# A change to a kernel

A Trainium2 kernel in raw Bass. Each change is traced through the code before it is run; then its result is given, and at the end why.

## The inputs

From the reference program:

~~~python
D_MODEL = 1024
BATCH = 1
SEQ = 512
DEPTH = 1
CONV_WIDTH = D_MODEL // 2
CONV_K = 3
GLA_HEADS = 4
GLA_DV = (D_MODEL // 2) // GLA_HEADS
GLA_DK = GLA_DV // 2
GLA_K = GLA_HEADS * GLA_DK
GLA_V = GLA_HEADS * GLA_DV
GLA_GATE_RANK = 16
GLA_TAU = 16.0
GLA_CHUNK = 64
MIX_WIDTH = CONV_WIDTH + GLA_V
IN_COLS = 3 * CONV_WIDTH + 2 * GLA_K + 2 * GLA_V + GLA_GATE_RANK
PEER_HEADS = 8
PEER_N_KEYS = 128
PEER_N_EXPERTS = PEER_N_KEYS * PEER_N_KEYS
PEER_TOPK = 16
PEER_QDIM = 256
PEER_HALF = PEER_QDIM // 2
PEER_BLOCK = 128
LN_EPS = 1e-5
RMS_EPS = 1e-6
kernel_name = "hybrid_conv_gla_peer_deepnorm_adaln"
_drawn_inputs = setup_inputs
def setup_inputs(seed: int = 0) -> dict:
    key = jax.random.key(seed)
    ks = jax.random.split(key, 20)
    beta = (8.0 * DEPTH) ** -0.25
    f32 = jnp.float32
    nrm = lambda k, shape, s: (jax.random.normal(k, shape, f32) * s)
    return {
        "x": nrm(ks[0], (BATCH, SEQ, D_MODEL), 1.0),
        "c": nrm(ks[1], (BATCH, D_MODEL), 1.0),
        "w_mod": nrm(ks[2], (D_MODEL, 6 * D_MODEL), 0.5 * D_MODEL ** -0.5),
        "b_mod": nrm(ks[3], (6 * D_MODEL,), 0.02),
        "w_in": nrm(ks[4], (D_MODEL, IN_COLS), D_MODEL ** -0.5),
        "conv_w": nrm(ks[5], (CONV_K, CONV_WIDTH), CONV_K ** -0.5),
        "gla_gate_up": nrm(ks[6], (GLA_GATE_RANK, GLA_K), GLA_GATE_RANK ** -0.5),
        "gla_gate_bias": nrm(ks[7], (GLA_K,), 0.1),
        "gla_norm_g": 1.0 + nrm(ks[8], (GLA_V,), 0.02),
        "w_out": nrm(ks[9], (MIX_WIDTH, D_MODEL), beta * MIX_WIDTH ** -0.5),
        "ln1_g": 1.0 + nrm(ks[10], (D_MODEL,), 0.02),
        "ln1_b": nrm(ks[11], (D_MODEL,), 0.02),
        "peer_wq": nrm(ks[12], (D_MODEL, PEER_HEADS * PEER_QDIM), D_MODEL ** -0.5),
        "peer_subkeys": nrm(ks[13], (PEER_HEADS, 2, PEER_N_KEYS, PEER_HALF), PEER_HALF ** -0.5),
        "peer_u": nrm(ks[14], (PEER_N_EXPERTS, D_MODEL), D_MODEL ** -0.5),
        "peer_v": nrm(ks[15], (PEER_N_EXPERTS, D_MODEL), beta),
        "ln2_g": 1.0 + nrm(ks[16], (D_MODEL,), 0.02),
        "ln2_b": nrm(ks[17], (D_MODEL,), 0.02),
    }
def setup_inputs(seed=0):
    import zlib
    import numpy as np
    out = dict(_drawn_inputs(seed))
    spreads = {}
    factors = {'gla_norm_g': 3.039, 'ln2_g': 2.868, 'ln2_b': 2.874}
    for name, (base, spread) in spreads.items():
        noise = np.random.default_rng([zlib.crc32(name.encode()), seed]).standard_normal(out[name].shape)
        drawn = base * np.exp(spread * noise) if base else spread * noise
        out[name] = __import__('jax').numpy.asarray(drawn.astype(out[name].dtype))
    for name, factor in factors.items():
        out[name] = (out[name] * factor).astype(out[name].dtype)
    return out
~~~

## The kernel

This version passes the check below. Parts that the changes do not touch are left out, as marked.

~~~python
from contextlib import ExitStack
import concourse.bass as bass
from concourse import mybir
F32 = mybir.dt.float32
U32 = mybir.dt.uint32
ALU = mybir.AluOpType
ACT = mybir.ActivationFunctionType
P = 128
LN_EPS = 1e-5
RMS_EPS = 1e-6
GLA_TAU = 16.0
CHUNK = 64
TOPK = 16
RING = 8
STEP = 2
LOWEST = -3.0e38
def build(nc, x, c, w_mod, b_mod, w_in, conv_w, gla_gate_up, gla_gate_bias, gla_norm_g, w_out,
          ln1_g, ln1_b, peer_wq, peer_subkeys, peer_u, peer_v, ln2_g, ln2_b, out):
    _, SEQ, D = x.shape
    KC = D // P
    NB = SEQ // P
    CW = conv_w.shape[1]
    CC = CW // P
    RANK, GK = gla_gate_up.shape
    GV = gla_norm_g.shape[0]
    GH = GV // P
    GP = GK // P
    DK = GK // GH
    NCH = SEQ // CHUNK
    HEADS, _, NKEYS, HALF = peer_subkeys.shape
    QD = 2 * HALF
    NG = HEADS * NB
    ALPHA = 2.0 ** 0.25
    assert NB == 4 and HALF == P and NKEYS == P
    ctx = ExitStack()
    with ctx:
        def sb(name, shape, dt=F32):
            return ctx.enter_context(nc.sbuf_tensor(name, shape, dt))
        def psum(name):
            return ctx.enter_context(nc.psum_tensor(name, [P, 1024], F32))
        def sem(name):
            return ctx.enter_context(nc.semaphore(name))
        u_ring = sb("u_ring", [P, RING, D])
        v_ring = sb("v_ring", [P, RING, D])
        x_sb = sb("x_sb", [P, NB, D])
# ... lines 46 to 48 left out
        rows = sb("rows", [P, 6 * D])
        mid = sb("mid", [P, 6656])
        gx = sb("gx", [P, 3 * 1024])
        wq_sb = sb("wq_sb", [P, KC, QD])
# ... lines 53 to 68 left out
        k_ = mid[:, 1024:2048].rearrange("p (c t) -> p c t", c=GP)
        v_ = mid[:, 2048:4096].rearrange("p (b e) -> p b e", b=NB)
        r_ = mid[:, 4096:6144].rearrange("p (h t) -> p h t", h=GH)
        glr = mid[0:RANK, 6144:6656]
        gx0, gx1, gx2 = (gx[:, 1024 * i:1024 * (i + 1)] for i in range(3))
        restart = misc[:, SEQ:2 * SEQ]
# ... lines 75 to 78 left out
        sq = gx1.rearrange("p (i t) -> p i t", i=2)
        rms = gx2.rearrange("p (i t) -> p i t", i=2)
        diag = mid[:, 0:2048].rearrange("p (s t) -> p s t", s=TOPK)
        ln_t = mid[:, 2048:3072]
        fold_tmp = mixT[:, KC - 2:KC, :].rearrange("p k t -> p (k t)")
        qT = mid[:, 4096:5120].rearrange("p (a t) -> p a t", a=2)
        sk_sb = misc[:, 0:2 * HALF].rearrange("p (a n) -> p a n", a=2)
        skT = misc[:, 2 * HALF:4 * HALF].rearrange("p (a n) -> p a n", a=2)
# ... lines 87 to 125 left out
        idx = sb("idx", [P, NB, TOPK], U32)
        mod_cols = rows[:, 0:2 * D]
        lng, lnb = rows[:, 0:D], rows[:, D:2 * D]
# ... lines 129 to 131 left out
        yps = [pa, pb]
        sps = [pd[:, 512 * i:512 * i + 256].rearrange("p (a n) -> p a n", a=2) for i in range(2)]
        s_par = sem("params_landed")
        s_bmod = sem("b_mod_landed")
# ... lines 136 to 139 left out
        s_ln2r = sem("ln2_rows_landed")
        s_wo = sem("w_out_landed")
        s_wq = sem("wq_landed")
        s_u = [sem(f"u_landed{i}") for i in range(RING)]
        s_v = [sem(f"v_landed{i}") for i in range(RING)]
        s_out = sem("out_stored")
        s_const = sem("constants_made")
        s_zero = sem("rows_zeroed")
# ... lines 148 to 177 left out
        s_x1 = sem("x1_ready")
        s_wop = sem("w_out_product_in_psum")
        s_lv = sem("ln_variance_ready")
        s_ls = sem("ln_std_ready")
        s_lnz = sem("w_out_product_read")
        s_h2 = sem("h2_ready")
        s_tp = sem("h2_transposed")
        s_tpe = sem("h2T_ready")
# ... lines 186 to 188 left out
        s_qe = sem("query_ready")
# ... lines 190 to 193 left out
        s_idx = sem("idx_ready")
        s_dot = sem("dot_done")
# ... lines 196 to 198 left out
        s_vu = sem("v_rows_used")
        s_yr = sem("y_read")
        s_fin = sem("result_ready")
        WT = 256
# ... lines 203 to 225 left out
        before = [max((m for m in range(j) if job_bank[m] == job_bank[j]), default=None) for j in range(len(jobs))]
        first_job = [min(j for j, job in enumerate(jobs) if job[0] == n) for n in range(len(tiles))]
        last_job = [max(j for j, job in enumerate(jobs) if job[0] == n) for n in range(len(tiles))]
        MT = 3 * KC
        def mod_tile(i):
            return (i, 0) if i < KC else ((i - KC) // 2, 2 * D * (1 + (i - KC) % 2))
        block = ctx.enter_context(nc.Block())
        @block.sync
        def _(sp):
            sp.dma_start(prow[0:8, :], c.rearrange("a (k p) -> (a k) p", p=P)).then_inc(s_par, 16)
            sp.dma_start(prow[8:10, :], gla_gate_bias.rearrange("(k p) -> k p", p=P)).then_inc(s_par, 16)
            sp.dma_start(prow[10:14, :], gla_norm_g.rearrange("(k p) -> k p", p=P)).then_inc(s_par, 16)
            sp.dma_start(prow[14:26, :], conv_w.rearrange("j (k p) -> (j k) p", p=P)).then_inc(s_par, 16)
            sp.wait_ge(s_zero, 1)
            sp.dma_start(rows[0:1, :], b_mod.rearrange("(a n) -> a n", a=1)).then_inc(s_bmod, 16)
            def load_mod(i):
                k, col = mod_tile(i)
                if i >= 4:
                    sp.wait_ge(s_mu, i - 3)
                sp.dma_start(m_ring[:, i % 4, :], w_mod[k * P:(k + 1) * P, col:col + 2 * D]).then_inc(s_m[i % 4], 16)
            def load_win(n):
                if n >= 4:
                    sp.wait_ge(s_job, last_job[n - 4] + 1)
                col = WT * tiles[n]
                width = min(WT, w_in.shape[1] - col)
                sp.dma_start(w_ring[:, n % 4, :, 0:width],
                             w_in[:, col:col + width].rearrange("(k p) c -> p k c", p=P)).then_inc(s_w[n % 4], 16)
            for i in range(4):
                load_mod(i)
            sp.dma_start(x_sb[:, :, :], x[0].rearrange("(b p) d -> p b d", p=P)).then_inc(s_x, 16)
            for i in range(4, KC):
                load_mod(i)
            sp.dma_start(gate_up[:, :], gla_gate_up).then_inc(s_wq, 16)
# ... lines 259 to 261 left out
            for n in range(4, len(tiles)):
# ... lines 263 to 267 left out
                if n == 7:
                    sp.wait_ge(s_mce, 1)
                    sp.dma_start(lng, ln1_g.partition_broadcast(P)).then_inc(s_lnr, 16)
                    sp.dma_start(lnb, ln1_b.partition_broadcast(P)).then_inc(s_lnr, 16)
                if n == 9:
                    sp.wait_ge(s_mu, MT)
                    sp.dma_start(wout[:, :, :], w_out.rearrange("(k p) n -> p k n", p=P)).then_inc(s_wo, 16)
            sp.wait_ge(s_o, GH)
            sp.dma_start(wq_sb[:, :, :], peer_wq[:, 0:QD].rearrange("(k p) c -> p k c", p=P)).then_inc(s_wq, 16)
            sp.dma_start(sk_sb, peer_subkeys[0].rearrange("a n d -> n a d")).then_inc(s_wq, 16)
            sp.wait_ge(s_x1, NB)
            sp.dma_start(lng, ln2_g.partition_broadcast(P)).then_inc(s_ln2r, 16)
            sp.dma_start(lnb, ln2_b.partition_broadcast(P)).then_inc(s_ln2r, 16)
            with sp.Fori(1, HEADS) as h:
                sp.wait_ge(s_ske, h)
                sp.dma_start(wq_sb[:, :, :], peer_wq[:, bass.ds(h * QD, QD)].rearrange("(k p) c -> p k c", p=P)).then_inc(s_wq, 16)
                sp.dma_start(sk_sb, peer_subkeys[bass.ds(h, 1)].rearrange("o a n d -> n (o a) d")).then_inc(s_wq, 16)
            for b in range(NB):
                sp.wait_ge(s_fin, b + 1)
                sp.dma_start(out[0, b * P:(b + 1) * P, :], x_sb[:, b, :]).then_inc(s_out, 16)
            sp.wait_ge(s_out, 16 * NB)
        @block.gpsimd
        def _(pool):
            nc.gpsimd.memset(rows[:, :], 0.0).then_inc(s_zero, 1)
            nc.gpsimd.memset(ident[:, :], 0.0)
            nc.gpsimd.memset(ones[:, :], 1.0)
            nc.gpsimd.memset(causal[:, :], 1.0)
            nc.gpsimd.memset(restart, 1.0)
            nc.gpsimd.iota(seq16[:, :], [[1, TOPK]], base=0, channel_multiplier=0,
                           allow_small_or_imprecise_dtypes=True)
            pool.drain()
            nc.gpsimd.affine_select(out=ident[:, :], in_=ident[:, :], compare_op=ALU.not_equal, fill=1.0,
                                    base=0, pattern=[[-1, P]], channel_multiplier=1)
            nc.gpsimd.affine_select(out=causal[:, :], in_=causal[:, :], compare_op=ALU.is_ge, fill=0.0,
                                    base=0, pattern=[[1, P]], channel_multiplier=-1)
            nc.gpsimd.memset(restart.rearrange("p (n t) -> p n t", t=CHUNK)[:, :, 0:1], 0.0)
            pool.drain()
            nc.gpsimd.memset(causal[0:CHUNK, CHUNK:P], 0.0).then_inc(s_const, 1)
            def gather(ring, table, idx_col, landed):
                pool.indirect_dma_start(ring, None, table[:, :],
                                        bass.IndirectOffsetOnAxis(ap=idx_col, axis=0)).then_inc(landed, 16)
            def slot(h, b, g, u=True, v=True):
                first = isinstance(g, int) and g < 2
                if u:
                    pool.wait_ge(s_idx, g + 1)
                    pool.nop(nofuse=True)
                for s in range(TOPK):
                    if u and s % STEP == 0 and not (g is 0 and s < RING):
                        pool.wait_ge(s_dot, 16 * g + s + STEP - RING)
                        pool.nop(nofuse=True)
                    if u:
                        gather(u_ring[:, s % RING, :], peer_u, idx[:, b, s:s + 1], s_u[s % RING])
                    if v and s == 0 and first:
                        pool.wait_ge(s_wop, NB)
                        pool.nop(nofuse=True)
                    if v and s % STEP == 0 and not (first and s < RING):
                        pool.wait_ge(s_vu, 16 * (g - 1) + s + STEP - RING)
                        pool.nop(nofuse=True)
                    if v:
                        gather(v_ring[:, s % RING, :], peer_v, idx[:, (b - 1) % NB, s:s + 1], s_v[s % RING])
            def times(dst, a, b):
                return nc.gpsimd.tensor_tensor(dst, a, b, ALU.mult)
            def plus(dst, a, b):
                return nc.gpsimd.tensor_tensor(dst, a, b, ALU.add)
            pool.wait_ge(s_rbe, 8)
            pool.wait_ge(s_lnr, 32)
            times(fold_tmp, lnb, scale2)
            pool.drain()
            plus(shift2, shift2, fold_tmp)
            times(scale2, scale2, lng).then_inc(s_fold, 1)
            pool.wait_ge(s_wo, 16)
            for k in range(KC):
                times(wout[:, k, :], wout[:, k, :], gate1).then_inc(s_wg, 1)
            def x1(b):
                pool.wait_ge(s_h2, b + 1)
                times(x_sb[:, b, :], x_sb[:, b, :], lng)
                pool.drain()
                plus(x_sb[:, b, :], x_sb[:, b, :], lnb).then_inc(s_x1, 1)
            x1(0)
            x1(1)
            for b in range(NB):
                slot(0, b, b, v=b > 0)
                if b < 2:
                    x1(b + 2)
            with pool.Fori(1, HEADS) as h:
                for b in range(NB):
                    slot(h, b, h * NB + b)
            slot(HEADS, 0, NG, u=False)
        @block.scalar
        def _(act):
            def copy(dst, src):
                return nc.scalar.activation(dst, src, ACT.Copy)
            act.wait_ge(s_colps, 1)
            copy(pcol[:, 0:26], bank[6][:, 0:26])
# ... lines 362 to 373 left out
            def mod_rows():
                for j in range(8):
                    act.wait_ge(s_rb, j + 1)
                    plus = 0.0 if j // 2 == 1 else 1.0
                    nc.scalar.activation(rows[:, 2 * D + 512 * j:2 * D + 512 * (j + 1)], bank[6 + j % 2],
                                         ACT.Identity, bias=plus).then_inc(s_rbe, 1)
            def gate_logs():
                zz = gx0.rearrange("p (c t) -> p c t", c=GP)
                for i in range(GP):
                    act.wait_ge(s_z, i + 1)
                    nc.scalar.activation(zz[:, i, :], bank[4 + i], ACT.Identity, bias=pcol[:, 8 + i:9 + i])
                act.drain()
                nc.scalar.activation(gx1, gx0, ACT.Abs)
                act.drain()
                nc.scalar.activation(gx1, gx1, ACT.Exp, scale=-1.0)
                act.drain()
                nc.scalar.activation(gx1, gx1, ACT.Ln, bias=1.0).then_inc(s_gs, 1)
            def gate_exps():
                act.wait_ge(s_gv, 1)
                nc.scalar.activation(gx0, gx1, ACT.Exp, scale=1.0 / GLA_TAU).then_inc(s_gs, 1)
                act.wait_ge(s_gv, 2)
                nc.scalar.activation(gx2, gx2, ACT.Exp, scale=1.0 / GLA_TAU).then_inc(s_gs, 1)
                nc.scalar.activation(gx1, gx1, ACT.Exp, scale=-1.0 / GLA_TAU).then_inc(s_gs, 1)
# ... lines 397 to 413 left out
            def square(hd):
                act.wait_ge(s_o, hd + 1)
                nc.scalar.activation(sq[:, hd % 2, :], bank[4 + hd % 2], ACT.Square).then_inc(s_sq, 1)
            def root(hd):
                act.wait_ge(s_msv, hd + 1)
                nc.scalar.activation(rms[:, hd % 2, :], rms[:, hd % 2, :], ACT.Sqrt).then_inc(s_rt, 1)
# ... lines 420 to 441 left out
            root(3)
            def ln_root(n):
                act.wait_ge(s_lv, n)
                nc.scalar.activation(std, mv[:, 1:2], ACT.Sqrt).then_inc(s_ls, 1)
            def copy_subkeys(h):
                act.wait_ge(s_skp, h + 1)
                copy(skT[:, :, :].rearrange("p a n -> p (a n)"), pc[:, 0:2 * NKEYS]).then_inc(s_ske, 1)
            def turned(b):
                act.wait_ge(s_tp, b + 1)
                copy(hT[:, :, b * P:(b + 1) * P],
                     pc[:, :].rearrange("p (k t) -> p k t", k=KC)).then_inc(s_tpe, 1)
            def query(b):
                act.wait_ge(s_qp, b + 1)
                copy(qT[:, :, b * P:(b + 1) * P],
                     pc[:, :].rearrange("p (a t) -> p a t", a=2)[:, :, 0:P]).then_inc(s_qe, 1)
            def softmax_top(g, par):
                act.wait_ge(s_top, g + 1)
                nc.scalar.activation(expo[:, par, :], top[:, par, :], ACT.Exp, bias=ntop[:, par, :],
                                     accum_out=esum[:, par, :]).then_inc(s_exp, 1)
            def slot(h, b, g, more=True, first=False):
                if first:
                    ln_root(2)
                    turned(1)
                    ln_root(3)
                    query(1)
                if more:
                    softmax_top(g + 1, (b + 1) % 2)
                if first:
                    turned(2)
                    ln_root(4)
                    query(2)
                    turned(3)
                    query(3)
                act.wait_ge(s_dot, 16 * g + 16)
                nc.scalar.activation(act_[:, b % 2, :], dots[:, b % 2, :], ACT.Gelu).then_inc(s_gel, 1)
                act.wait_ge(s_coef, g + 1)
                for s in range(TOPK):
                    if not first:
                        act.wait_ge(s_vu, 16 * (g - 1) + s + 1)
                    nc.scalar.activation(diag[:, s, :], ident[:, :], ACT.Copy,
                                         scale=coef[:, b % 2, s:s + 1]).then_inc(s_diag, 1)
            def next_head(h):
                act.wait_ge(s_qp, NB + h)
                copy(qT[:, :, :].rearrange("p a t -> p (a t)"), pc[:, :]).then_inc(s_qe, 1)
                copy_subkeys(h)
            ln_root(1)
            copy_subkeys(0)
            turned(0)
            query(0)
            softmax_top(0, 0)
            for b in range(NB):
                slot(0, b, b, first=b == 0)
                if b == 1:
                    next_head(1)
            with act.Fori(1, HEADS - 1) as h:
                for b in range(NB):
                    slot(h, b, h * NB + b)
                    if b == 1:
                        next_head(h + 1)
            for b in range(NB):
                slot(HEADS - 1, b, NG - NB + b, more=b < NB - 1)
                if b > 0:
                    ln_root(NB + b)
            ln_root(2 * NB)
        @block.vector
        def _(dve):
            dve.wait_ge(s_col, 1)
            dve.wait_ge(s_bmod, 16)
            for i in range(MT):
                k, col = mod_tile(i)
                dve.wait_ge(s_m[i % 4], 16 * (i // 4 + 1))
                acc = rows[:, col:col + 2 * D]
                nc.vector.scalar_tensor_tensor(out=acc, in0=m_ring[:, i % 4, :], scalar=siluc[:, k:k + 1],
                                               in1=acc, op0=ALU.mult, op1=ALU.add).then_inc(s_mu, 1)
# ... lines 516 to 538 left out
            def conv_job(j):
                _, kind, i = jobs[j]
                dve.wait_ge(s_job, j + 1)
                src = bank[job_bank[j]]
                if kind == "ch":
                    at_cc = next(m for m, job in enumerate(jobs) if job[1:] == ("cc", i))
                    dve.wait_ge(s_ja, read_by[at_cc][1])
                    nc.vector.tensor_tensor(uconv[:, i, :], src, cgate[:, i, :], ALU.mult).then_inc(s_jv, 1)
                    return
                y = mixT[:, i, :]
                tap = [pcol[:, 14 + CC * t + i:15 + CC * t + i] for t in range(3)]
                dve.drain()
                nc.vector.tensor_scalar(y, uconv[:, i, :], tap[2], None, ALU.mult)
                dve.drain()
                for back in (1, 2):
                    nc.vector.scalar_tensor_tensor(out=y[:, back:SEQ], in0=uconv[:, i, 0:SEQ - back],
                                                   scalar=tap[2 - back], in1=y[:, back:SEQ],
                                                   op0=ALU.mult, op1=ALU.add)
                    dve.drain()
                nc.vector.tensor_tensor(y, y, src, ALU.mult).then_inc(s_jv, 1)
            ebt = gx0.rearrange("p (c t) -> p c t", c=GP)
            def states(i):
                dve.wait_ge(s_kv, i + 1)
                kv = pb[:, :].rearrange("p (o n e) -> p n o e", o=2, e=P)
                nc.vector.tensor_copy(state[i][:, 0, :], kv[:, 0, 0, :])
                dve.drain()
                for n in range(1, NCH - 1):
                    last = nc.vector.scalar_tensor_tensor(
                        out=state[i][:, n, :], in0=state[i][:, n - 1, :],
                        scalar=ebt[:, i, CHUNK * n + CHUNK - 1:CHUNK * (n + 1)], in1=kv[:, n // 2, n % 2, :],
                        op0=ALU.mult, op1=ALU.add)
                    dve.drain() if n < NCH - 2 else last.then_inc(s_st, 1)
            def mask(hd):
                dve.wait_ge(s_at, hd + 1)
                if hd >= 2:
                    dve.wait_ge(s_o, hd - 1)
                keep = causal[:, :].bitcast(U32).unsqueeze(1).to_broadcast((P, NB, P))
                nc.vector.copy_predicated(attn[:, hd % 2], keep,
                                          bank[6 + hd % 2].rearrange("p (b t) -> p b t", b=NB)).then_inc(s_am, 1)
            def normalise(hd):
                dve.wait_ge(s_ms, hd + 1)
                nc.vector.tensor_scalar(rms[:, hd % 2, :], bank[2 + hd % 2], 1.0 / P, RMS_EPS,
                                        ALU.mult, ALU.add).then_inc(s_msv, 1)
                dve.wait_ge(s_rt, hd + 1)
                nc.vector.reciprocal(rms[:, hd % 2, :], rms[:, hd % 2, :])
                dve.drain()
                y = mixT[:, CC + hd, :]
                nc.vector.tensor_tensor(y, bank[4 + hd % 2], rms[:, hd % 2, :], ALU.mult)
                dve.drain()
                nc.vector.scalar_tensor_tensor(out=y, in0=y, scalar=pcol[:, 10 + hd:11 + hd], in1=r_[:, hd, :],
                                               op0=ALU.mult, op1=ALU.mult).then_inc(s_mix, 1)
# ... lines 590 to 604 left out
            normalise(3)
            for j in range(conv + 8, conv + 12):
                conv_job(j)
            def standardise(n, dst):
                for i in range(2):
                    nc.vector.bn_stats(stats[:, i, :], ln_t[:, 512 * i:512 * (i + 1)])
                dve.drain()
                nc.vector.bn_aggr(mv, stats)
                dve.drain()
                nc.vector.tensor_scalar(mv[:, 1:2], mv[:, 1:2], LN_EPS, None, ALU.add).then_inc(s_lv, 1)
                dve.wait_ge(s_ls, n)
                nc.vector.reciprocal(rstd, std)
                dve.drain()
                nc.vector.tensor_scalar(dst, ln_t, mv[:, 0:1], rstd, ALU.subtract, ALU.mult)
                dve.drain()
            def front(b):
                dve.wait_ge(s_wop, b + 1)
                nc.vector.scalar_tensor_tensor(out=ln_t, in0=x_sb[:, b, :], scalar=ALPHA, in1=yps[(b + 1) % 2][:, :],
                                               op0=ALU.mult, op1=ALU.add).then_inc(s_lnz, 1)
                dve.drain()
                standardise(b + 1, x_sb[:, b, :])
                nc.vector.tensor_tensor(h2[:, b, :], x_sb[:, b, :], scale2, ALU.mult)
                dve.drain()
                nc.vector.tensor_tensor(h2[:, b, :], h2[:, b, :], shift2, ALU.add).then_inc(s_h2, 1)
            def top16(values, best_, where, rest_):
                nc.vector.max(best_[:, 0:8], values)
                dve.drain()
                nc.vector.max_index(where[:, 0:8], best_[:, 0:8], values)
                last = nc.vector.match_replace(out=rest_, in_to_replace=best_[:, 0:8], in_values=values,
                                               imm_value=LOWEST)
                dve.drain()
                nc.vector.max(best_[:, 8:16], rest_)
                dve.drain()
                nc.vector.max_index(where[:, 8:16], best_[:, 8:16], rest_)
                return last
            def select(g, b):
                par = b % 2
                dve.wait_ge(s_sc, g + 1)
                dve.nop(nofuse=True)
                for p in range(2):
                    last = top16(sps[par][:, p, :], best[:, p, :], besti[:, p, :], rest[:, p, :])
                last.then_inc(s_scr, 1)
                dve.drain()
                nc.vector.tensor_tensor(cand, best[:, 0, :].unsqueeze(2).to_broadcast((P, TOPK, TOPK)),
                                        best[:, 1, :].unsqueeze(1).to_broadcast((P, TOPK, TOPK)), ALU.add)
                nc.vector.tensor_copy(bestf, besti)
                dve.drain()
                top16(cand.rearrange("p a b -> p (a b)"), top[:, par, :], pos, cand2.rearrange("p a b -> p (a b)"))
                nc.vector.tensor_scalar(ntop[:, par, :], top[:, par, 0:1], -1.0, None, ALU.mult).then_inc(s_top, 1)
                dve.drain()
                nc.vector.tensor_scalar(part[:, :, 0], pos, 4, None, ALU.logical_shift_right)
                nc.vector.tensor_scalar(part[:, :, 1], pos, TOPK - 1, None, ALU.bitwise_and)
                dve.drain()
                nc.vector.tensor_copy(partf, part)
                dve.drain()
                whole = (P, TOPK, 2, TOPK)
                nc.vector.tensor_tensor(pick, seq16[:, :].unsqueeze(1).unsqueeze(1).to_broadcast(whole),
                                        partf.unsqueeze(3).to_broadcast(whole), ALU.is_equal)
                dve.drain()
                nc.vector.tensor_tensor(pick, pick, bestf.unsqueeze(1).to_broadcast(whole), ALU.mult)
                dve.drain()
                nc.vector.tensor_reduce(keys, pick, mybir.AxisListType.X, ALU.add)
                dve.drain()
                nc.vector.scalar_tensor_tensor(out=idx[:, b, :], in0=keys[:, :, 0], scalar=float(NKEYS),
                                               in1=keys[:, :, 1], op0=ALU.mult, op1=ALU.add).then_inc(s_idx, 1)
                dve.drain()
            def add_y(g, b, into_new):
                dve.wait_ge(s_vu, 16 * g + 16)
                y = yps[b % 2][:, :]
                if into_new:
                    nc.vector.tensor_copy(yacc[:, b, :], y).then_inc(s_yr, 1)
                else:
                    nc.vector.tensor_tensor(yacc[:, b, :], yacc[:, b, :], y, ALU.add).then_inc(s_yr, 1)
            def dot(b, g, s):
                dve.wait_ge(s_u[s % RING], 16 * (2 * g + s // RING + 1))
                row = u_ring[:, s % RING, :]
                nc.vector.tensor_tensor_reduce(out=row, in0=row, in1=h2[:, b, :], scale=1.0, scalar=0.0,
                                               op0=ALU.mult, op1=ALU.add,
                                               accum_out=dots[:, b % 2, s:s + 1]).then_inc(s_dot, 1)
            def weights(b, g):
                dve.wait_ge(s_exp, g + 1)
                nc.vector.reciprocal(rsum, esum[:, b % 2, :])
                dve.drain()
                dve.wait_ge(s_gel, g + 1)
                nc.vector.scalar_tensor_tensor(out=coef[:, b % 2, :], in0=act_[:, b % 2, :], scalar=rsum,
                                               in1=expo[:, b % 2, :], op0=ALU.mult, op1=ALU.mult).then_inc(s_coef, 1)
            def slot(h, b, g, more=True):
                if more:
                    select(g + 1, (b + 1) % NB)
                for s in range(TOPK):
                    dot(b, g, s)
                weights(b, g)
            def finish(b):
                dve.wait_ge(s_x1, b + 1)
                dve.drain()
                nc.vector.tensor_tensor(ln_t, yacc[:, b, :], gate2, ALU.mult)
                dve.drain()
                nc.vector.scalar_tensor_tensor(out=ln_t, in0=x_sb[:, b, :], scalar=ALPHA, in1=ln_t,
                                               op0=ALU.mult, op1=ALU.add)
                dve.drain()
                standardise(NB + b + 1, ln_t)
                nc.vector.tensor_tensor(ln_t, ln_t, lng, ALU.mult)
                dve.drain()
                nc.vector.tensor_tensor(x_sb[:, b, :], ln_t, lnb, ALU.add).then_inc(s_fin, 1)
            front(0)
            dve.drain()
            select(0, 0)
            front(1)
            for s in range(RING):
                dot(0, 0, s)
            front(2)
            for s in range(RING, TOPK):
                dot(0, 0, s)
            select(1, 1)
            front(3)
            weights(0, 0)
            for b in range(1, NB):
                slot(0, b, b)
                add_y(b - 1, b - 1, True)
            nc.vector.memset(yacc[:, NB - 1, :], 0.0)
            dve.drain()
            with dve.Fori(1, HEADS - 1) as h:
                for b in range(NB):
                    g = h * NB + b
                    slot(h, b, g)
                    add_y(g - 1, (b - 1) % NB, False)
            dve.wait_ge(s_ln2r, 32)
            for b in range(NB):
                g = NG - NB + b
# ... lines 734 to 740 left out
        def _(pe):
# ... lines 742 to 757 left out
            def mod_rows():
                pe.wait_ge(s_mu, MT)
                for j in range(8):
                    if j >= 2:
                        pe.wait_ge(s_rbe, j - 1)
                    nc.tensor.matmul(bank[6 + j % 2], ones[:, :], rows[:, 2 * D + 512 * j:2 * D + 512 * (j + 1)],
                                     start=True, stop=True).then_inc(s_rb, 1)
            def gates():
                pe.wait_ge(s_wq, 16)
                pe.wait_ge(s_ja, 1)
                for i in range(GP):
                    nc.tensor.matmul(bank[4 + i], gate_up[:, i * P:(i + 1) * P], glr, start=True,
                                     stop=True).then_inc(s_z, 1)
            def project(j):
                n, kind, i = jobs[j]
# ... lines 773 to 793 left out
            def turn_keys():
                pe.wait_ge(s_gv, 3)
                kl = gx2.rearrange("p (c t) -> p c t", c=GP)
                for i in range(GP):
                    for b in range(NB):
                        mm = nc.tensor.transpose(bank[4 + i][:, b * P:(b + 1) * P], kl[:, i, b * P:(b + 1) * P],
                                                 ident[:, :])
                    mm.then_inc(s_klp, 1)
# ... lines 802 to 818 left out
            def scores_of(hd):
                i, lo = hd // 2, DK * (hd % 2)
                if hd >= 2:
                    pe.wait_ge(s_am, hd - 1)
                for b in range(NB):
                    mm = nc.tensor.matmul(bank[6 + hd % 2][:, b * P:(b + 1) * P],
                                          k_[lo:lo + DK, i, b * P:(b + 1) * P],
                                          q_[lo:lo + DK, i, b * P:(b + 1) * P], start=True, stop=True)
                mm.then_inc(s_at, 1)
# ... lines 828 to 844 left out
            def mean_square(hd):
                pe.wait_ge(s_sq, hd + 1)
                if hd < 2:
                    pe.wait_ge(s_st, GP)
                else:
                    pe.wait_ge(s_msv, hd - 1)
                nc.tensor.matmul(bank[2 + hd % 2], ones[:, :], sq[:, hd % 2, :], start=True, stop=True).then_inc(s_ms, 1)
            for j in range(n_attn):
                project(j)
# ... lines 854 to 882 left out
            for j in range(conv + 8, conv + 12):
                project(j)
            def scores(g, b):
                if not (isinstance(g, int) and g < 2):
                    pe.wait_ge(s_scr, g - 1)
                for p in range(2):
                    mm = nc.tensor.matmul(sps[b % 2][:, p, :], qT[:, p, b * P:(b + 1) * P], skT[:, p, :],
                                          start=True, stop=True)
                mm.then_inc(s_sc, 1)
            def subkeys(h):
                pe.wait_ge(s_wq, 16 * (2 * h + 3))
                for p in range(2):
                    mm = nc.tensor.transpose(pc[:, NKEYS * p:NKEYS * (p + 1)], sk_sb[:, p, :], ident[:, :])
                mm.then_inc(s_skp, 1)
            def mix(b, halves=(0, 1)):
                if b >= 2:
                    pe.wait_ge(s_lnz, b - 1)
                for half in halves:
                    for n, k in enumerate([*range(CC, KC), *range(CC)]):
                        if b == 0 and half == 0 and n == 0:
                            pe.wait_ge(s_mix, GH)
                            pe.wait_ge(s_jv, counts["v"] - 2)
                        if b == 0 and half == 0 and n == KC - 2:
                            pe.wait_ge(s_jv, counts["v"])
                        if b == 0 and half == 0:
                            pe.wait_ge(s_wg, k + 1)
                        mm = nc.tensor.matmul(yps[(b + 1) % 2][:, 512 * half:512 * (half + 1)], mixT[:, k, b * P:(b + 1) * P],
                                              wout[:, k, 512 * half:512 * (half + 1)], start=n == 0, stop=n == KC - 1)
                if 1 in halves:
                    mm.then_inc(s_wop, 1)
            def front(b):
                pe.wait_ge(s_h2, b + 1)
                if b > 0:
                    pe.wait_ge(s_qe, b)
                for k in range(KC):
                    mm = nc.tensor.transpose(pc[:, k * P:(k + 1) * P], h2[:, b, k * P:(k + 1) * P], ident[:, :])
                mm.then_inc(s_tp, 1)
                pe.wait_ge(s_tpe, b + 1)
                for p in range(2):
                    for k in range(KC):
                        mm = nc.tensor.matmul(pc[:, 512 * p:512 * p + P], wq_sb[:, k, p * P:(p + 1) * P],
                                              hT[:, k, b * P:(b + 1) * P], start=k == 0, stop=k == KC - 1)
                mm.then_inc(s_qp, 1)
                pe.wait_ge(s_qe, b + 1)
                scores(b, b)
            def next_query(h, p):
                if p == 0:
                    pe.wait_ge(s_wq, 16 * (2 * h + 3))
                    pe.wait_ge(s_ske, h)
                for k in range(KC):
                    mm = nc.tensor.matmul(pc[:, 512 * p:512 * (p + 1)], wq_sb[:, k, p * P:(p + 1) * P],
                                          hT[:, k, :], start=k == 0, stop=k == KC - 1)
                if p == 1:
                    mm.then_inc(s_qp, 1)
                    pe.wait_ge(s_qe, NB + h)
                    subkeys(h)
            def weigh(g, b):
                if not (isinstance(g, int) and g < 2):
                    pe.wait_ge(s_yr, g - 1)
                for s in range(TOPK):
                    pe.wait_ge(s_diag, 16 * g + s + 1)
                    pe.wait_ge(s_v[s % RING], 16 * (2 * g + s // RING + 1))
                    for half in range(2):
                        mm = nc.tensor.matmul(yps[b % 2][:, 512 * half:512 * (half + 1)], diag[:, s, :],
                                              v_ring[:, s % RING, 512 * half:512 * (half + 1)],
                                              start=s == 0, stop=s == TOPK - 1)
                    mm.then_inc(s_vu, 1)
            mix(0)
            subkeys(0)
            mix(1, halves=(0,))
            pe.wait_ge(s_ske, 1)
            front(0)
            mix(1, halves=(1,))
            mix(2)
            front(1)
            mix(3)
            front(2)
            front(3)
            for b in range(1, NB):
                if b == 2:
                    pe.wait_ge(s_ske, 2)
                if b >= 2:
                    scores(b + 2, (b + 2) % NB)
                weigh(b - 1, b - 1)
                if b == 1:
                    next_query(1, 0)
                    next_query(1, 1)
            with pe.Fori(1, HEADS - 1) as h:
                for b in range(NB):
                    g = h * NB + b
                    if b == 2:
                        pe.wait_ge(s_ske, h + 2)
                    scores(g + 2, (b + 2) % NB)
                    weigh(g - 1, (b - 1) % NB)
                    if b < 2:
                        next_query(h + 1, b)
            for b in range(NB):
                g = NG - NB + b
                if b < 2:
                    scores(g + 2, b + 2)
                weigh(g - 1, (b - 1) % NB)
            weigh(NG - 1, NB - 1)
_INS = ["x", "c", "w_mod", "b_mod", "w_in", "conv_w", "gla_gate_up", "gla_gate_bias", "gla_norm_g", "w_out",
        "ln1_g", "ln1_b", "peer_wq", "peer_subkeys", "peer_u", "peer_v", "ln2_g", "ln2_b"]
def kernel(**inputs):
# ... lines 988 to 992 left out
    for name in _INS:
        a = np.ascontiguousarray(inputs[name])
        arrays[f"in_{name}"] = a
        args.append(nc.dram_tensor(f"in_{name}", a.shape, mybir.dt.from_np(a.dtype), kind="ExternalInput").ap())
    args.append(nc.dram_tensor("out_0", inputs["x"].shape, F32, kind="ExternalOutput").ap())
# ... lines 998 to 1001 left out
~~~

## The check

Each version is built for the chip and then run in the instruction-level simulator with its race detector on. The run must end, and the outputs must be finite and agree with the reference within bounds. A version can fail by a data race, a semaphore race, a deadlock, NaN or inf, wrong values, a read of memory that it has not written, or a refusal by the build. The simulator fills memory that was never written with NaN and refuses most reads of bytes that still belong to an earlier tile.

## Change 1, to the kernel above

~~~diff
--- before.py
+++ after.py
@@ -79,7 +79,7 @@
         sq = gx1.rearrange("p (i t) -> p i t", i=2)
         rms = gx2.rearrange("p (i t) -> p i t", i=2)
         diag = mid[:, 0:2048].rearrange("p (s t) -> p s t", s=TOPK)
-        ln_t = mid[:, 2048:3072]
+        ln_ts = [mid[:, 2048:3072], mid[:, 5120:6144]]
         fold_tmp = mixT[:, KC - 2:KC, :].rearrange("p k t -> p (k t)")
         qT = mid[:, 4096:5120].rearrange("p (a t) -> p a t", a=2)
         sk_sb = misc[:, 0:2 * HALF].rearrange("p (a n) -> p a n", a=2)
@@ -236,8 +236,6 @@
             sp.dma_start(prow[8:10, :], gla_gate_bias.rearrange("(k p) -> k p", p=P)).then_inc(s_par, 16)
             sp.dma_start(prow[10:14, :], gla_norm_g.rearrange("(k p) -> k p", p=P)).then_inc(s_par, 16)
             sp.dma_start(prow[14:26, :], conv_w.rearrange("j (k p) -> (j k) p", p=P)).then_inc(s_par, 16)
-            sp.wait_ge(s_zero, 1)
-            sp.dma_start(rows[0:1, :], b_mod.rearrange("(a n) -> a n", a=1)).then_inc(s_bmod, 16)
             def load_mod(i):
                 k, col = mod_tile(i)
                 if i >= 4:
@@ -252,6 +250,8 @@
                              w_in[:, col:col + width].rearrange("(k p) c -> p k c", p=P)).then_inc(s_w[n % 4], 16)
             for i in range(4):
                 load_mod(i)
+            sp.wait_ge(s_zero, 1)
+            sp.dma_start(rows[0:1, :], b_mod.rearrange("(a n) -> a n", a=1)).then_inc(s_bmod, 16)
             sp.dma_start(x_sb[:, :, :], x[0].rearrange("(b p) d -> p b d", p=P)).then_inc(s_x, 16)
             for i in range(4, KC):
                 load_mod(i)
@@ -275,13 +275,13 @@
             sp.wait_ge(s_o, GH)
             sp.dma_start(wq_sb[:, :, :], peer_wq[:, 0:QD].rearrange("(k p) c -> p k c", p=P)).then_inc(s_wq, 16)
             sp.dma_start(sk_sb, peer_subkeys[0].rearrange("a n d -> n a d")).then_inc(s_wq, 16)
-            sp.wait_ge(s_x1, NB)
-            sp.dma_start(lng, ln2_g.partition_broadcast(P)).then_inc(s_ln2r, 16)
-            sp.dma_start(lnb, ln2_b.partition_broadcast(P)).then_inc(s_ln2r, 16)
             with sp.Fori(1, HEADS) as h:
                 sp.wait_ge(s_ske, h)
                 sp.dma_start(wq_sb[:, :, :], peer_wq[:, bass.ds(h * QD, QD)].rearrange("(k p) c -> p k c", p=P)).then_inc(s_wq, 16)
                 sp.dma_start(sk_sb, peer_subkeys[bass.ds(h, 1)].rearrange("o a n d -> n (o a) d")).then_inc(s_wq, 16)
+            sp.wait_ge(s_x1, NB)
+            sp.dma_start(lng, ln2_g.partition_broadcast(P)).then_inc(s_ln2r, 16)
+            sp.dma_start(lnb, ln2_b.partition_broadcast(P)).then_inc(s_ln2r, 16)
             for b in range(NB):
                 sp.wait_ge(s_fin, b + 1)
                 sp.dma_start(out[0, b * P:(b + 1) * P, :], x_sb[:, b, :]).then_inc(s_out, 16)
@@ -306,8 +306,11 @@
             def gather(ring, table, idx_col, landed):
                 pool.indirect_dma_start(ring, None, table[:, :],
                                         bass.IndirectOffsetOnAxis(ap=idx_col, axis=0)).then_inc(landed, 16)
+            def gather_u(b, s):
+                gather(u_ring[:, s % RING, :], peer_u, idx[:, b, s:s + 1], s_u[s % RING])
+            def gather_v(b, s):
+                gather(v_ring[:, s % RING, :], peer_v, idx[:, b, s:s + 1], s_v[s % RING])
             def slot(h, b, g, u=True, v=True):
-                first = isinstance(g, int) and g < 2
                 if u:
                     pool.wait_ge(s_idx, g + 1)
                     pool.nop(nofuse=True)
@@ -316,15 +319,12 @@
                         pool.wait_ge(s_dot, 16 * g + s + STEP - RING)
                         pool.nop(nofuse=True)
                     if u:
-                        gather(u_ring[:, s % RING, :], peer_u, idx[:, b, s:s + 1], s_u[s % RING])
-                    if v and s == 0 and first:
-                        pool.wait_ge(s_wop, NB)
-                        pool.nop(nofuse=True)
-                    if v and s % STEP == 0 and not (first and s < RING):
+                        gather_u(b, s)
+                    if v and s % STEP == 0:
                         pool.wait_ge(s_vu, 16 * (g - 1) + s + STEP - RING)
                         pool.nop(nofuse=True)
                     if v:
-                        gather(v_ring[:, s % RING, :], peer_v, idx[:, (b - 1) % NB, s:s + 1], s_v[s % RING])
+                        gather_v((b - 1) % NB, s)
             def times(dst, a, b):
                 return nc.gpsimd.tensor_tensor(dst, a, b, ALU.mult)
             def plus(dst, a, b):
@@ -343,12 +343,28 @@
                 times(x_sb[:, b, :], x_sb[:, b, :], lng)
                 pool.drain()
                 plus(x_sb[:, b, :], x_sb[:, b, :], lnb).then_inc(s_x1, 1)
+            slot(0, 0, 0, v=False)
+            pool.wait_ge(s_wop, NB)
+            pool.nop(nofuse=True)
+            for s in range(RING):
+                gather_v(0, s)
+            pool.wait_ge(s_idx, 2)
+            pool.nop(nofuse=True)
+            for s in range(TOPK):
+                if s % STEP == 0:
+                    pool.wait_ge(s_dot, 16 + s + STEP - RING)
+                    pool.nop(nofuse=True)
+                gather_u(1, s)
+                if s < RING:
+                    if s % STEP == 0:
+                        pool.wait_ge(s_vu, s + STEP)
+                        pool.nop(nofuse=True)
+                    gather_v(0, s + RING)
             x1(0)
             x1(1)
-            for b in range(NB):
-                slot(0, b, b, v=b > 0)
-                if b < 2:
-                    x1(b + 2)
+            for b in range(2, NB):
+                slot(0, b, b)
+                x1(b)
             with pool.Fori(1, HEADS) as h:
                 for b in range(NB):
                     slot(h, b, h * NB + b)
@@ -458,28 +474,21 @@
                 act.wait_ge(s_top, g + 1)
                 nc.scalar.activation(expo[:, par, :], top[:, par, :], ACT.Exp, bias=ntop[:, par, :],
                                      accum_out=esum[:, par, :]).then_inc(s_exp, 1)
-            def slot(h, b, g, more=True, first=False):
-                if first:
-                    ln_root(2)
-                    turned(1)
-                    ln_root(3)
-                    query(1)
-                if more:
-                    softmax_top(g + 1, (b + 1) % 2)
-                if first:
-                    turned(2)
-                    ln_root(4)
-                    query(2)
-                    turned(3)
-                    query(3)
+            def gelu(b, g):
                 act.wait_ge(s_dot, 16 * g + 16)
                 nc.scalar.activation(act_[:, b % 2, :], dots[:, b % 2, :], ACT.Gelu).then_inc(s_gel, 1)
+            def diagonals(b, g):
                 act.wait_ge(s_coef, g + 1)
                 for s in range(TOPK):
-                    if not first:
+                    if g is not 0:
                         act.wait_ge(s_vu, 16 * (g - 1) + s + 1)
                     nc.scalar.activation(diag[:, s, :], ident[:, :], ACT.Copy,
                                          scale=coef[:, b % 2, s:s + 1]).then_inc(s_diag, 1)
+            def slot(b, g, more=True):
+                if more:
+                    softmax_top(g + 1, (b + 1) % 2)
+                gelu(b, g)
+                diagonals(b, g)
             def next_head(h):
                 act.wait_ge(s_qp, NB + h)
                 copy(qT[:, :, :].rearrange("p a t -> p (a t)"), pc[:, :]).then_inc(s_qe, 1)
@@ -489,17 +498,28 @@
             turned(0)
             query(0)
             softmax_top(0, 0)
-            for b in range(NB):
-                slot(0, b, b, first=b == 0)
+            ln_root(2)
+            gelu(0, 0)
+            ln_root(3)
+            turned(1)
+            query(1)
+            diagonals(0, 0)
+            softmax_top(1, 1)
+            ln_root(4)
+            for b in range(2, NB):
+                turned(b)
+                query(b)
+            for b in range(1, NB):
+                slot(b, b)
                 if b == 1:
                     next_head(1)
             with act.Fori(1, HEADS - 1) as h:
                 for b in range(NB):
-                    slot(h, b, h * NB + b)
+                    slot(b, h * NB + b)
                     if b == 1:
                         next_head(h + 1)
             for b in range(NB):
-                slot(HEADS - 1, b, NG - NB + b, more=b < NB - 1)
+                slot(b, NG - NB + b, more=b < NB - 1)
                 if b > 0:
                     ln_root(NB + b)
             ln_root(2 * NB)
@@ -605,7 +625,7 @@
             normalise(3)
             for j in range(conv + 8, conv + 12):
                 conv_job(j)
-            def standardise(n, dst):
+            def standardise(n, ln_t, dst):
                 for i in range(2):
                     nc.vector.bn_stats(stats[:, i, :], ln_t[:, 512 * i:512 * (i + 1)])
                 dve.drain()
@@ -617,15 +637,18 @@
                 dve.drain()
                 nc.vector.tensor_scalar(dst, ln_t, mv[:, 0:1], rstd, ALU.subtract, ALU.mult)
                 dve.drain()
+            def add_x(b):
+                dve.wait_ge(s_wop, b + 1)
+                nc.vector.scalar_tensor_tensor(out=ln_ts[b % 2], in0=x_sb[:, b, :], scalar=ALPHA,
+                                               in1=yps[(b + 1) % 2][:, :],
+                                               op0=ALU.mult, op1=ALU.add).then_inc(s_lnz, 1)
+                dve.drain()
             def front(b):
-                dve.wait_ge(s_wop, b + 1)
-                nc.vector.scalar_tensor_tensor(out=ln_t, in0=x_sb[:, b, :], scalar=ALPHA, in1=yps[(b + 1) % 2][:, :],
-                                               op0=ALU.mult, op1=ALU.add).then_inc(s_lnz, 1)
-                dve.drain()
-                standardise(b + 1, x_sb[:, b, :])
+                standardise(b + 1, ln_ts[b % 2], x_sb[:, b, :])
                 nc.vector.tensor_tensor(h2[:, b, :], x_sb[:, b, :], scale2, ALU.mult)
                 dve.drain()
                 nc.vector.tensor_tensor(h2[:, b, :], h2[:, b, :], shift2, ALU.add).then_inc(s_h2, 1)
+                dve.drain()
             def top16(values, best_, where, rest_):
                 nc.vector.max(best_[:, 0:8], values)
                 dve.drain()
@@ -695,6 +718,7 @@
                     dot(b, g, s)
                 weights(b, g)
             def finish(b):
+                ln_t = ln_ts[b % 2]
                 dve.wait_ge(s_x1, b + 1)
                 dve.drain()
                 nc.vector.tensor_tensor(ln_t, yacc[:, b, :], gate2, ALU.mult)
@@ -702,23 +726,31 @@
                 nc.vector.scalar_tensor_tensor(out=ln_t, in0=x_sb[:, b, :], scalar=ALPHA, in1=ln_t,
                                                op0=ALU.mult, op1=ALU.add)
                 dve.drain()
-                standardise(NB + b + 1, ln_t)
+                standardise(NB + b + 1, ln_t, ln_t)
                 nc.vector.tensor_tensor(ln_t, ln_t, lng, ALU.mult)
                 dve.drain()
                 nc.vector.tensor_tensor(x_sb[:, b, :], ln_t, lnb, ALU.add).then_inc(s_fin, 1)
+            add_x(0)
             front(0)
-            dve.drain()
             select(0, 0)
+            add_x(1)
             front(1)
-            for s in range(RING):
+            for s in range(TOPK):
                 dot(0, 0, s)
+            weights(0, 0)
+            add_x(2)
+            add_x(3)
             front(2)
-            for s in range(RING, TOPK):
-                dot(0, 0, s)
             select(1, 1)
             front(3)
-            weights(0, 0)
-            for b in range(1, NB):
+            for s in range(RING):
+                dot(1, 1, s)
+            select(2, 2)
+            for s in range(RING, TOPK):
+                dot(1, 1, s)
+            weights(1, 1)
+            add_y(0, 0, True)
+            for b in range(2, NB):
                 slot(0, b, b)
                 add_y(b - 1, b - 1, True)
             nc.vector.memset(yacc[:, NB - 1, :], 0.0)
@@ -936,10 +968,10 @@
                     mm.then_inc(s_qp, 1)
                     pe.wait_ge(s_qe, NB + h)
                     subkeys(h)
-            def weigh(g, b):
+            def weigh(g, b, experts=range(TOPK)):
                 if not (isinstance(g, int) and g < 2):
                     pe.wait_ge(s_yr, g - 1)
-                for s in range(TOPK):
+                for s in experts:
                     pe.wait_ge(s_diag, 16 * g + s + 1)
                     pe.wait_ge(s_v[s % RING], 16 * (2 * g + s // RING + 1))
                     for half in range(2):
@@ -954,19 +986,20 @@
             front(0)
             mix(1, halves=(1,))
             mix(2)
+            mix(3)
             front(1)
-            mix(3)
+            pe.wait_ge(s_lnz, NB)
+            weigh(0, 0, range(RING))
             front(2)
             front(3)
-            for b in range(1, NB):
+            weigh(0, 0, range(RING, TOPK))
+            next_query(1, 0)
+            next_query(1, 1)
+            for b in range(2, NB):
                 if b == 2:
                     pe.wait_ge(s_ske, 2)
-                if b >= 2:
-                    scores(b + 2, (b + 2) % NB)
+                scores(b + 2, (b + 2) % NB)
                 weigh(b - 1, b - 1)
-                if b == 1:
-                    next_query(1, 0)
-                    next_query(1, 1)
             with pe.Fori(1, HEADS - 1) as h:
                 for b in range(NB):
                     g = h * NB + b
~~~

### Trace

1. The hunks in order.
   - `ln_t` becomes two buffers, mid[2048:3072] and mid[5120:6144].
   - The b_mod load (s_zero, s_bmod) moves behind four `load_mod` calls.
   - In sync, `wait_ge(s_x1, NB)` and the two ln2 loads move from before to after the head loop that refills wq_sb and sk_sb.
   - Pool gets `gather_u` and `gather_v`; groups 0 and 1 are written out by hand; x1(0) and x1(1) move after them, while x1(2) and x1(3) follow slots 2 and 3.
   - Scalar splits its slot into `gelu` and `diagonals` and reorders group 0.
   - Vector splits `front` into `add_x` and `front`, passes ln_t as an argument and reorders groups 0 and 1.
   - TensorE moves mix(3) before front(1) and splits weigh(0, 0) around front(2) and front(3).

2. The second ln buffer lies over r_ heads 2 and 3 (mid 4096:6144). The last printed reader is `normalise(3)` on Vector, before add_x(1) on the same engine, with later conv jobs, drains and semaphore waits between them. qT ends at 5120, diag at 2048 and the first buffer at 3072, so these ranges are disjoint. That closes the overlap.

3. b_mod: Vector still has `dve.wait_ge(s_bmod, 16)` before its first accumulation. The first four ring loads need no s_mu wait, so the DMA is reached. Closed.

4. Does TensorE still get through? mix(0) gives s_wop 1. front(0) needs s_h2 1, which Vector gives after add_x(0) and ln_root(1). mix(1) second half gives s_wop 2. mix(2) needs s_lnz 1. mix(3) needs s_lnz 2, from add_x(1), which needs only s_wop 2. front(1) needs s_h2 2, then s_tpe 2 and s_qe 2.
   - Scalar reaches turned(1) after gelu(0,0) (s_dot 16) and ln_root(3) (s_lv 3).
   - Vector gives s_lv 3 after weights(0,0), add_x(2) and add_x(3). These need s_exp 1, s_gel 1, s_wop 3 and s_wop 4, all produced earlier. No cycle.

5. weigh(0, 0, range(8)) writes yps[0], last written by mix(3). `pe.wait_ge(s_lnz, NB)` puts it after add_x(3). It needs s_diag 1 to 8 and the first v rows. `diagonals(0, 0)` follows query(1), which TensorE has already supplied, and has no s_vu wait for g 0. Pool issues v rows 0 to 7 after s_wop 4. The group left open holds pa's banks while front(2) and front(3) use pc and pd, so `start` there does not clear its bits.

6. Pool group 1: u gather s waits s_dot s+10. At s=0 that is 10, at s=7 it is 17 rounded to pairs (the s=6 wait is 16), at s=14 it is 24. Dots to 16 precede s_idx 2 on Vector; dots to 24 come from `dot(1, 1, s)` before select(2,2). v gathers 8 to 15 wait s_vu 2, 4, 6, 8, matching the first eight products. Slot 2 begins at s_vu 10, which covers experts 8 and 9 in ring slots 0 and 1. The counts hold.

7. Remainder of the prologue. select(1,1) needs s_sc 2 from front(1), already passed. front(3) on Vector needs ln_root(4), after softmax_top(1,1), which needs s_top 2 from select(1,1). TensorE front(2) needs turned(2), after ln_root(4). scores(3,3) waits s_scr 2, from select(1,1). select(2,2) needs s_sc 3 from front(2). No cycle found.

8. The sync move: what did the removed earlier wait protect? The loop now begins right after the head-0 loads. At h=1 it runs `sp.wait_ge(s_ske, h)`, which is s_ske ≥ 1, then DMAs head 1's columns into all of `wq_sb[:, :, :]`. s_ske reaches 1 at copy_subkeys(0), after subkeys(0). TensorE itself executes `pe.wait_ge(s_ske, 1)` before front(0), so the wait is met before any head-0 query matmul has run.
   front(0) to front(3) read `wq_sb[:, k, p * P:(p + 1) * P]` as head 0 weights.

9. Was that ordered before? Formerly sync needed s_x1 4. x1(3) sat behind Pool's slot(0,1,1), whose v gather at s=8 waited s_vu 2. That came from weigh(0,0), issued after front(3), and matmuls complete in program order by the Trainium skill's TensorE page. So every head-0 read was complete before head 1's load.
   In the changed order nothing else links them. Between the head-0 load and the h=1 load sync has only s_ske 1. The h=1 DMA is not made to wait for s_qp 1 to 4 or anything after them.

10. Can the queue shape save it? front(0) cannot start its query matmuls before s_h2 1, the transposes and s_tpe 1. front(1) to front(3) come even later, behind mix(2), mix(3), sixteen gathered dot products and eight weighted rows. The DMA is free to go from s_ske 1. So the write overlaps or precedes reads with no ordering edge, on any schedule. At least the later fronts would use head 1's weights, hence wrong values besides.

11. h=2 waits s_ske 2, after subkeys(1), which follows next_query(1). That iteration and later ones are ordered; only h=1 is uncovered. sk_sb at h=1 is safe, since s_ske 1 implies that the transposes have read it. s_wq targets of 48 and 80 are still cumulative: `pe.wait_ge(s_wq, 48)` comes before s_ske 1, so head 1's increments cannot meet it early.

12. The ln2 loads remain behind s_x1 4 and Vector still waits s_ln2r 32 before its last groups. Sync reaches them once s_ske 7 is seen, without depending on those last groups. No deadlock.

13. Ranking: the only fault is the head-1 write of wq_sb unordered with TensorE's reads in front(0) to front(3). It is certain on every schedule, and the detector meets it before outputs can be compared. Wrong values would be the consequence if it were not detected. The forecast is a data race. Left-out lines hold sync's middle loads and buffer declarations, but the wait list between the two wq_sb loads is printed in full.

Verdict before the run: it fails with a data race (chance of passing: 3 in 100).

### Result

The version failed with a data race.

~~~text
RaceCondition: Single-core race (core 0)
READ(wq_sb) without proper synchronization with prior op WRITE(wq_sb) that updates wq_landed to 64, but this READ only waited on wq_landed >= 48. The prior op is SDMA packets on HWDGE queue of SP (qSPDynamicHW) engines 0,1,2,3,4,5,6,7,8,9,10,11,12,13,14,15 (#49 on engine 0).
Prior Instruction I-144 :  SP DMACopy out=[dt.float32@wq_sb_set:[[2048, 128], [256, 8], [1, 256]], R64[SP_bcreg0_lo:SP_bcreg0_hi]] in=[dt.float32@in_peer_wq_set:R[SP_tmp_142][[2048, 128], [262144, 8], [1, 256]], R64[SP_bcreg0_lo:SP_bcreg0_hi]] queue=qSPDynamicHW mode=Copy oob_is_err=True cce_op=AluOpType.bypass single_packet=False ant_dge_precooked=True  update:S[wq_landed]+=16
Current Instruction I-4071 :  PE Matmult wait:S[h2T_ready]>=1 out=[dt.float32@pc_set:[[1024, 128], [1, 128]]] in=[dt.float32@hT_set:[[4096, 128], [1, 128]], dt.float32@wq_sb_set:[[2048, 128], [1, 128]]] start_tensor_calc=True stop_tensor_calc=False tile_size=(128, 128) tile_position=(0, 0) 
~~~

## Trying a fix

Steps 8 to 10 found this fault. I-144 is the h=1 load of `wq_sb`, raising `wq_landed` to 64; I-4071 is a `front` query matmul, still head 0's, ordered only behind `wq_landed` 48. The load must wait for all four `front` calls: `s_qp` at `NB`.

~~~diff
--- before.py
+++ after.py
@@ -276,4 +276,5 @@
             sp.dma_start(wq_sb[:, :, :], peer_wq[:, 0:QD].rearrange("(k p) c -> p k c", p=P)).then_inc(s_wq, 16)
             sp.dma_start(sk_sb, peer_subkeys[0].rearrange("a n d -> n a d")).then_inc(s_wq, 16)
+            sp.wait_ge(s_qp, NB)
             with sp.Fori(1, HEADS) as h:
                 sp.wait_ge(s_ske, h)
~~~

The fourth `s_qp` increment sits on the last query matmul of `front(3)`, so head 1's load follows every head-0 read; later loads stay ordered by `s_ske`. No deadlock is expected: `front(3)` needs only the loads that bring `s_wq` to 48, and `next_query(1, 0)`, which needs 80, comes after it. The fifth increment follows the four counted on TensorE. The risk is a hidden fault in the other reorderings or in overlays on left-out lines. Chance of passing: 87 in 100.

The patched version passed the check.

The passing run confirms the missing order and bears out that the added wait causes no deadlock; the patched version was not run on a chip. The patch cures the fault: head 1's `wq_sb` load now follows the last head-0 query matmul. It gives up the freedom of head 1's `sk_sb` load, safe after `s_ske` 1, to go earlier. Waiting inside the loop at h = 1 would do the same.

## Why change 1 failed

A DMA refill may start only when the last compute instruction that reads the old contents is done. At h = 1 `s_ske` answers for the readers of `sk_sb`, not for those of `wq_sb`; there only the moved wait, through the chain of step 9, had covered the latter. A chip could be harmed too (not run): the Trainium skill's overview calls unsynchronised access to the same memory a real hazard, and head 1's weights could enter head 0's queries.

The trace in hindsight. The forecast was right. Steps 8 and 9 decided it: the h = 1 wait on `s_ske` 1, and the `s_x1` chain that had covered it.

Step 2 is false in "r_ heads 2 and 3 (mid 4096:6144)": that is all of `r_`, and heads 2 and 3 are 5120:6144. Its closing rests partly on left-out lines.

Step 10 is false in "overlaps or precedes reads with no ordering edge, on any schedule": the missing edge holds on every schedule, but the DMA's timing is not fixed, so an overlap is likely, not certain. For the same reason the claim that the later fronts "would use head 1's weights" is likely, not certain. It is also false in putting `front(1)` behind "eight weighted rows": TensorE issues `weigh(0, 0, range(RING))` after `front(1)`, so only `front(2)` and `front(3)` come behind those rows.

The patched version passed, so the deadlock doubts of steps 4, 7 and 12 and the overlap and count doubts of steps 2, 5, 6 and 11 are settled for the simulator only.

To carry over. When a wait and the loads behind it are moved past a loop that refills a buffer, list what else that wait ordered. Then check that the loop's first refill still waits for the last reader of the old contents, not just for the reader of a neighbouring buffer.
